# A change to a kernel

A Trainium2 kernel in raw Bass. Each change is traced through the code before it is run; then its result is given, and at the end why.

## The inputs

From the reference program:

~~~python
D_MODEL = 1024
BATCH = 1
SEQ = 256
DEPTH = 2
HEAD_DIM = 64
ATTN_SCALE = HEAD_DIM ** -0.5
ROPE_THETA = 10000.0
Q_BLOCK = 128
NEG_INF = -1e30
NORM_EPS = 1e-6
A_HEADS = D_MODEL // (4 * HEAD_DIM)
A_KV_HEADS = max(1, A_HEADS // 2)
A_WINDOW = 128
B_HEADS = D_MODEL // (4 * HEAD_DIM)
B_KV_HEADS = 1
CMP_STRIDE = 16
CMP_LEN = 2 * CMP_STRIDE
CMP_HIDDEN = 4 * HEAD_DIM
SLC_LEN = 64
SLC_TOPK = 16
NSA_WINDOW = 512
SLC_FORCED_SCORE = 1e9
C_HEAD_DIM = 128
C_HEADS = D_MODEL // (2 * C_HEAD_DIM)
CONV_WIDTH = 4
GDN_CHUNK = 64
D_FF_RAW = -(-8 * D_MODEL // 3)
D_FF = -(-D_FF_RAW // 256) * 256
A_Q = A_HEADS * HEAD_DIM
A_KV = A_KV_HEADS * HEAD_DIM
B_Q = B_HEADS * HEAD_DIM
B_KV = B_KV_HEADS * HEAD_DIM
B_GATES = 3 * B_HEADS
C_QK = C_HEADS * C_HEAD_DIM
MIX_WIDTH = A_Q + B_Q + C_QK
IN_SPLITS = (A_Q, A_KV, A_KV, B_Q, B_KV, B_KV, B_KV, B_KV, B_KV, B_KV, B_GATES, 3 * C_QK, C_QK, C_HEADS, C_HEADS)
IN_WIDTH = sum(IN_SPLITS)
N_HEADS = 16
A_HEADS_2 = 8
def setup_inputs(seed=0):
    out = dict(first_inputs(seed))
    for name, value in second_inputs(seed + 1).items():
        if name != "x":
            out[name + "_2"] = value
    return out
def setup_inputs(seed=0):
    import zlib
    import numpy as np
    out = dict(_drawn_inputs(seed))
    spreads = {}
    factors = {'attn_sinks': 5.828,
     'cmp_pe_k': 8.0,
     'cmp_pe_v': 3.861,
     'idx_k_norm_2': 3.211,
     'ffn_norm_2': 2.752,
     'conv_b_2': 2.769,
     'final_norm_2': 2.835}
    for name, (base, spread) in spreads.items():
        noise = np.random.default_rng([zlib.crc32(name.encode()), seed]).standard_normal(out[name].shape)
        drawn = base * np.exp(spread * noise) if base else spread * noise
        out[name] = jnp.asarray(drawn.astype(out[name].dtype))
    for name, factor in factors.items():
        out[name] = (out[name] * factor).astype(out[name].dtype)
    return out
~~~

## The kernel

This version passes the check below. Parts that the changes do not touch are left out, as marked.

~~~python
import concourse.bass as bass
from concourse import mybir
from contextlib import ExitStack
F32 = mybir.dt.float32
ALU = mybir.AluOpType
ACT = mybir.ActivationFunctionType
AX = mybir.AxisListType
P = 128
S = 256
QT = S // P
D = 1024
KT = D // P
HD = 64
NG = 4
L1 = 2
# ... lines 16 to 21 stand in the diff
NEG = -1e30
N_CMP = S // 16 - 1
CMP_PAIRS = 16
# ... lines 25 to 33 stand in the diff
V1W = 668
V2 = dict(norm_attn=(0, 8), norm_ffn=(8, 8), conv_w=(16, 132), conv_b=(148, 44))
V2W = 192
CN = dict(cos=(0, 256), sin=(256, 256), ident=(512, 128), rot=(640, 128), ones=(768, 128), halves=(896, 128),
          upper=(1024, 128), strict=(1152, 128), levels=(1280, 896), causal0=(2176, 128), band1=(2304, 256),
          causal1=(2560, 256), cmp_mask=(2816, 30), cmp_valid=(2846, 30), final1=(2876, 8), final2=(2884, 8),
          knorm=(2892, 1), eps=(2893, 1))
CNW = 2894
class Chain:
    def __init__(self, eng, sem):
        self.eng, self.sem, self.n = eng, sem, 0
    def mark(self, ins):
        self.n += 1
        ins.then_inc(self.sem, 1)
# ... lines 48 to 52 left out
def hybrid_then_mixture(nc, xT, c, vec1, vec2, consts, dist, table, ada, w_mix, w_tok, w_cmp, w_out, w_gu, w_dn,
                        even_in, even_tail, odd_in, w_o2, w_up2, w_dn2, y, bias_dram,
                        bias_wide):
    phases = {}
    count = dict(chunk=0, event=0, tile=0)
    chunk_end = []
    def phase(name, chunks, events, tiles):
        phases[name] = dict(n0=count["chunk"], e0=count["event"], t0=count["tile"], chunks=chunks)
        for ev in events:
            count["event"] += ev
            chunk_end.append(count["event"])
# ... lines 64 to 73 stand in the diff
    phase("even", 8, [4, 4, 2, 4, 4, 2, 4, 4], 28)
    phase("tail", 1, [3], 3)
    phase("o0", 2, [4] * 2, 8)
# ... lines 77 to 86 left out
    with ctx:
        def sb(name, shape):
            return ctx.enter_context(nc.sbuf_tensor(name, shape, F32))
        def sem(name):
            return ctx.enter_context(nc.semaphore(name))
        ring = sb("ring", [P, SLOTS, KT * CH])
# ... lines 93 to 95 left out
        v1 = sb("v1", [P, L1, V1W])
        v2 = sb("v2", [P, 2, V2W])
        cn = sb("cn", [P, CNW])
# ... lines 99 to 120 stand in the diff
                size *= n
            flat = arena[:, at:at + size]
# ... lines 123 to 140 left out
        knT = view(8704, NCH, GD)
# ... lines 142 to 149 left out
        U = view(10240, NCH, GD)
# ... lines 151 to 157 left out
        raw = view(21056, 8, S)
        dist_sb = view(21056, 2, BIAS_W)[0:33]
        tab_rows = view(21824, 2, BIAS_W)[0:16]
        rot = view(11264, 7, S)
        xpe = view(16384, 2, CMP_PAIRS * N_CMP).rearrange("p a (k n) -> p a k n", k=CMP_PAIRS)
# ... lines 163 to 172 left out
        bank = ctx.enter_context(nc.psum_tensor("bank", [P, 8, 512], F32))
        def vec(l, name):
            at, n = V1[name]
            return v1[:, l, at:at + n]
        def vec_b(l, name):
            at, n = V2[name]
            return v2[:, l, at:at + n]
        def const(name):
            at, n = CN[name]
            return cn[:, at:at + n]
        ident = const("ident")
        upper = const("upper")
        def over(ap, n):
            return ap.rearrange("p (a m) -> p a m", a=1).to_broadcast([ap.shape[0], n, ap.shape[1]])
# ... lines 187 to 197 stand in the diff
        hn_ready = sem("hn_ready")
        h_ready = sem("h_ready")
# ... lines 200 to 203 left out
        xpe_ready = sem("xpe_ready")
# ... lines 205 to 213 left out
        probs_ready = sem("probs_ready")
        trans_ready = sem("trans_ready")
        pt_ready = sem("pt_ready")
        pv_done = sem("pv_done")
        o_evac = sem("o_evac")
# ... lines 219 to 258 left out
        dve_chain = sem("dve_chain")
        act_chain = sem("act_chain")
        pool_chain = sem("pool_chain")
        units = []
# ... lines 263 to 266 left out
        LO, HI = slice(0, HD), slice(HD, P)
# ... lines 268 to 322 left out
        def evacs_before(u):
            return sum(units[i]["end"] for i in range(u))
        def key_tiles(u):
            w = units[u]["w"]
            return [(kt, min(P, w - kt * P)) for kt in range((w + P - 1) // P)]
# ... lines 328 to 336 stand in the diff
                sp.dma_start(ring[:, n % SLOTS, 0:size], src).then_inc(slot_in[n % SLOTS], 16)
            def load_phase(name, src, per_chunk, size):
                ph = phases[name]
                n0, e0, chunks = ph["n0"], ph["e0"], ph["chunks"]
                turns = (chunks - SLOTS) // SLOTS if per_chunk else 0
                for j in range(min(SLOTS, chunks)):
                    load(n0 + j, src[j], size)
                if turns > 1:
                    with sp.Fori(0, turns) as i:
                        for j in range(SLOTS):
                            sp.wait_ge(gemm_ready, i * (SLOTS * per_chunk) + e0 + per_chunk * (j + 1))
                            sp.dma_start(ring[:, (n0 + j) % SLOTS, 0:size].rearrange("p (a n) -> p a n", a=1),
                                         src[bass.ds(i * SLOTS + SLOTS + j, 1)].rearrange("a p n -> p a n"))\
                                .then_inc(slot_in[(n0 + j) % SLOTS], 16)
                    done = SLOTS * (turns + 1)
                else:
                    done = min(SLOTS, chunks)
                for j in range(done, chunks):
# ... lines 355 to 364 stand in the diff
                    sp.dma_start(bias_wide, bass.AP(tensor=bias_dram.tensor, offset=0,
                                                    ap=[[BIAS_W, 32], [0, P], [1, BIAS_W]])).then_inc(wide_out, 16)
                load_phase(f"gu{l}", w_gu[l], 4, full)
                load_phase(f"dn{l}", w_dn[l], 1, FT * P)
            sp.wait_ge(wide_out, 16)
            sp.wait_ge(gemm_freed, phases["gu1"]["t0"])
            for a in range(2):
                skewed = bass.AP(tensor=bias_wide.tensor, offset=a * 16 * P * BIAS_W + P - 1,
                                 ap=[[BIAS_W - 1, P], [P * BIAS_W, 16], [1, S]])
                sp.dma_start(bias2[:, a, :, :], skewed).then_inc(bias_in, 16)
# ... lines 375 to 387 left out
        def _(pe):
            def chunk_in(n):
                pe.wait_ge(slot_in[n % SLOTS], 16 * (n // SLOTS + 1))
# ... lines 391 to 396 left out
            def weights(n, cols):
                return ring[:, n % SLOTS, 0:KT * cols].rearrange("p (k n) -> p k n", k=KT)
            def channel_tile(out, w, col, src):
                for k in range(KT):
                    last = nc.tensor.matmul(out, w[:, k, col:col + P], src[:, k, :], start=(k == 0), stop=(k == KT - 1))
                last.then_inc(gemm_ready, 1)
            def token_tile(out, w, lo, hi, src, qt):
# ... lines 404 to 406 left out
                last.then_inc(gemm_ready, 1)
            def norm_sums(n):
                for k in range(KT):
                    if k % 2 == 0:
                        pe.wait_ge(sq_ready, 4 * n + k // 2 + 1)
# ... lines 412 to 431 stand in the diff
                    U = units[u]
                    if u >= 2:
                        pe.wait_ge(logits_done, u - 1)
                    for s in range(NG):
                        last = nc.tensor.matmul(bank[:, 2 * (u % 2) + s // 2, (s % 2) * S:(s % 2) * S + U["w"]],
                                                U["q"][s], U["k"][s], start=True, stop=True)
                    last.then_inc(scores_ready, 1)
                def transposes(u):
                    pe.wait_ge(probs_ready, u + 1)
                    if u >= 1:
                        pe.wait_ge(pt_ready, u)
# ... lines 443 to 449 stand in the diff
                    pe.wait_ge(pt_ready, u + 1)
                    if U["start"] and evacs_before(u):
                        pe.wait_ge(o_evac, evacs_before(u))
                    tiles = key_tiles(u)
                    for lo, hi, v in U["pv"]:
                        for kt, n in tiles:
                            last = nc.tensor.matmul(
# ... lines 457 to 468 stand in the diff
                u_end = stages[f"hybrid{l}"][1]
                def group(j, srcs, done):
                    if j >= 4:
                        pe.wait_ge(gt_copied, done)
                    for i, src in enumerate(srcs):
                        last = nc.tensor.transpose(bank[:, j % 4, i * P:i * P + P], src, ident)
                    last.then_inc(gt_ready, 1)
                pe.wait_ge(silu_ready, 3 * (l + 1))
# ... lines 477 to 489 stand in the diff
                    + [[qn[:, 4 * cc + i, :] for i in range(4)] for cc in range(2)] + [[qd[:, i, :] for i in range(4)]]
# ... lines 491 to 499 stand in the diff
                for lv in range(LEVELS):
                    pe.wait_ge(mb_ready, l * LEVELS + lv + 1)
                    for half in range(2):
                        if lv:
                            pe.wait_ge(x_upd, l * 2 * LEVELS + 2 * (lv - 1) + half + 1)
                        for i in range(4):
                            ch = 4 * half + i
# ... lines 507 to 512 stand in the diff
                            ch = 4 * half + i
                            if lv < LEVELS - 1:
# ... lines 515 to 539 left out
                for i in range(GH):
                    nc.tensor.matmul(bank[:, 6, i * P:i * P + P], qdT[:, i, :], st[:, i, :], start=True, stop=False)
# ... lines 542 to 547 stand in the diff
            def projection(name, src, tiles_from):
                ph = phases[name]
# ... lines 550 to 553 left out
                    channel_tile(bank[:, j % 4, 0:S], weights(ph["n0"] + j // 4, CH), (j % 4) * P, src)
            def up(name):
                ph = phases[name]
                n0, t0 = ph["n0"], ph["t0"]
                def one(j, arrived, free):
                    w = weights(n0 + j, CH)
                    pe.wait_ge(slot_in[(n0 + j) % SLOTS], arrived)
# ... lines 561 to 564 left out
                pe.wait_ge(gemm_freed, t0)
# ... lines 566 to 570 left out
            def down(name):
                ph = phases[name]
                n0, t0 = ph["n0"], ph["t0"]
                for j in range(KT):
                    chunk_in(n0 + j)
                    tile_free(name, j)
                    w = ring[:, (n0 + j) % SLOTS, 0:FT * P].rearrange("p (k n) -> p k n", k=FT)
                    for k in range(FT):
# ... lines 579 to 591 stand in the diff
                for j in range(22):
                    if j < 20:
# ... lines 594 to 598 left out
                        channel_tile(bank[:, j % 4, 0:S], weights(ph["n0"] + j // 4, CH), (j % 4) * P, h)
                        if j >= 8 and j < 14:
                            t = j - 8
                            pe.wait_ge(gemm_freed, ph["t0"] + t + 1)
# ... lines 603 to 610 left out
                        token_tile(bank[:, j % 4, :], weights(ph["n0"] + 5, CH), 0, CH, h, j - 20)
# ... lines 612 to 614 left out
                    token_tile(bank[:, (22 + qt) % 4, 0:TOKW], weights(phases[f"tok{l}"]["n0"], TOKW), 0, TOKW, h, qt)
# ... lines 616 to 705 left out
        def _(act):
            ch = Chain(act, act_chain)
            def norm_squares(n):
                for j in range(4):
                    if norm_input[n]:
                        act.wait_ge(gemm_freed, phases[norm_input[n]]["t0"] + 2 * j + 2)
# ... lines 712 to 718 left out
            def norm_shift(n, l, part):
# ... lines 720 to 726 stand in the diff
                nc.scalar.activation(dst, src, func).then_inc(gemm_freed, 1)
# ... lines 728 to 740 stand in the diff
                    if u >= 2:
                        act.wait_ge(pv_done, u - 1)
                    for kt, m in key_tiles(u):
# ... lines 744 to 752 stand in the diff
                def group(j, dst):
# ... lines 754 to 760 left out
                nc.scalar.activation(small[:, 88:92], vec(l, "a_log"), ACT.Exp).then_inc(g_fun, 1)
                act.wait_ge(g_arg, 5 * l + 2)
                nc.scalar.activation(small[:, 64:64 + NCH], small[:, 64:64 + NCH], ACT.Ln).then_inc(g_fun, 1)
                act.wait_ge(g_arg, 5 * l + 3)
                nc.scalar.activation(small[:, 128:144], small[:, 128:144], ACT.Sqrt, bias=const("eps")).then_inc(g_fun, 1)
# ... lines 766 to 796 left out
                nc.scalar.activation(small[:, 152:160], small[:, 144:152], ACT.Sqrt, bias=const("eps"), scale=1.0 / GD)\
# ... lines 798 to 805 stand in the diff
            act.wait_ge(tab_copied, 2)
            act.dma_start(bias_dram.rearrange("a h d -> h a d"), tab_rows[:, :, :]).then_inc(tab_out, 16)
            n = 0
            for l in range(L1):
# ... lines 810 to 813 left out
                e0 = phases[f"in{l}"]["e0"]
# ... lines 815 to 854 left out
            for l, name in enumerate(("even", "odd")):
# ... lines 856 to 894 left out
                with act.Fori(0, 11) as i:
# ... lines 896 to 903 left out
                    for b in range(2):
                        act.wait_ge(gemm_freed, i * 4 + ph["t0"] + 2 * b + 2)
# ... lines 906 to 909 left out
        def _(dve):
            V = nc.vector
            ch = Chain(dve, dve_chain)
            def normalise(n, scale, out, sig):
                dve.wait_ge(std_ready, n + 1)
                ch(V.reciprocal(rstd[:, :], std[:, :]))
                for k in range(KT):
                    V.scalar_tensor_tensor(out=out[:, k, :], in0=x[:, k, :], scalar=scale[:, k:k + 1], in1=rstd[:, :],
                                           op0=ALU.mult, op1=ALU.mult).then_inc(sig, 1)
# ... lines 919 to 929 stand in the diff
                        ch(V.tensor_tensor(out, out, U["sel"], ALU.add))
                    red = V.tensor_reduce(out=negm[:, b, :], in_=out, op=ALU.max, axis=AX.X, negate=True)
                    if U["sink"] is not None:
                        ch(red)
                        ch(V.scalar_tensor_tensor(out=negm[:, b, :], in0=U["sink"], scalar=-1.0, in1=negm[:, b, :],
                                                  op0=ALU.mult, op1=ALU.min))
# ... lines 936 to 945 stand in the diff
                    if U["gate"] is not None:
# ... lines 947 to 949 left out
                def evac(u):
                    U = units[u]
# ... lines 952 to 954 left out
                    for s, rows, tile in U["evac"]:
# ... lines 956 to 964 stand in the diff
                        evac(u - 1)
            def delta_net(l):
                a = small[:, 64:64 + NCH]
                relu = small[:, 72:72 + NCH]
                ea, g, gc = small[:, 88:92], small[:, 96:96 + NCH], small[:, 104:104 + NCH]
# ... lines 970 to 976 left out
                V.tensor_copy(a, small[:, 80:88]).then_inc(g_arg, 1)
# ... lines 978 to 980 left out
                V.tensor_scalar(a, a, 1.0, None, ALU.add).then_inc(g_arg, 1)
# ... lines 982 to 986 left out
                V.tensor_copy(gB, along(g, P)).then_inc(g_ready, 1)
                dve.wait_ge(gt_copied, 15 * l + 4)
                for qk in range(2):
                    ch(V.tensor_tensor(sq_tok, tok[:, qk], tok[:, qk], ALU.mult))
                    last = V.tensor_reduce(out=rqk[:, NCH * qk:NCH * qk + NCH], in_=sq_tok, op=ALU.add, axis=AX.X)
# ... lines 992 to 998 stand in the diff
                for cc in range(2):
# ... lines 1000 to 1017 left out
                ch.mark(V.tensor_tensor(kd, kn[:, 0:GH], along(ekd[:, 0:GH], GD), ALU.mult))
                V.tensor_tensor(qd, qn[:, GH:NCH], along(eg[:, GH:NCH], GD), ALU.mult).then_inc(scaled, 1)
# ... lines 1020 to 1026 stand in the diff
                V.tensor_tensor(MT, MT, over(const("strict"), NCH), ALU.mult).then_inc(mt_ready, 1)
                for lv in range(LEVELS):
                    for half in range(2):
                        hs = slice(4 * half, 4 * half + 4)
                        if lv == 0:
                            dve.wait_ge(mb_ready, l * LEVELS + 1)
                            dve.wait_ge(t1_ready, l * 2 * LEVELS + half + 1)
                            ps = bank[:, half, :].rearrange("p (a n) -> p a n", a=4)
                            V.tensor_tensor(X[:, hs], over(ident, 4), ps, ALU.subtract)
                            V.tensor_tensor(XT[:, hs], over(ident, 4), MbT[:, 0, hs], ALU.subtract).then_inc(x_upd, 1)
                        else:
                            dve.wait_ge(dx_ready, l * 2 * (LEVELS - 1) + 2 * (lv - 1) + half + 1)
                            if lv < LEVELS - 1:
                                ps = bank[:, 2 + half, :].rearrange("p (a n) -> p a n", a=4)
                                V.tensor_tensor(X[:, hs], X[:, hs], ps, ALU.subtract)
                            ps = bank[:, 4 + half, :].rearrange("p (a n) -> p a n", a=4)
# ... lines 1043 to 1051 left out
                for cc in range(2):
                    cs = slice(GH * cc, GH * cc + GH)
                    ps = bank[:, 4 + 2 * cc, :].rearrange("p (a n) -> p a n", a=4)
# ... lines 1055 to 1057 left out
                V.tensor_tensor(o_n, o_n, z.rearrange("p c (h n) -> p (c h) n", h=GH), ALU.mult).then_inc(on_ready, 1)
            def residual(name, gate):
                ph = phases[name]
                for k in range(KT):
                    dve.wait_ge(gemm_ready, ph["e0"] + k + 1)
                    ps = bank[:, k % 4, 0:S]
                    if gate is None:
                        ins = V.tensor_tensor(x[:, k, :], x[:, k, :], ps, ALU.add)
                    else:
# ... lines 1067 to 1085 stand in the diff
                    dve.wait_ge(rot_ready, 6 * l + t + 1)
                    ch.mark(V.tensor_tensor(tmp[:, 0, :], raw[:, t, :], const("cos"), ALU.mult))
                    ch(V.tensor_tensor(tmp[:, 1, :], bank[:, 4 + t % 2, 0:S], const("sin"), ALU.mult))
                    V.tensor_tensor(rot[:, t, :], tmp[:, 0, :], tmp[:, 1, :], ALU.add).then_inc(rope_done, 1)
# ... lines 1090 to 1095 stand in the diff
                    for tap in range(4):
                        if tap:
                            ch.wait()
                        for t in range(4 * part, 4 * part + 4):
                            src, wt = conv_in[:, t, tap:tap + S], cw[:, tap, t:t + 1]
                            if tap == 0:
                                ins = V.tensor_scalar(conv[:, t, :], src, wt, None, ALU.mult)
                            else:
                                ins = V.scalar_tensor_tensor(out=conv[:, t, :], in0=src, scalar=wt, in1=conv[:, t, :],
                                                             op0=ALU.mult, op1=ALU.add)
                            if tap == 3 and t % 4 == 3:
# ... lines 1107 to 1127 stand in the diff
                        dve.wait_ge(sg_ready, i * 2 + FT * l + b + 1)
                        dve.wait_ge(gemm_ready, i * 4 + ph["e0"] + 2 * b + 2)
                        V.tensor_tensor(act_T[:, bass.ds(i * 2 + b, 1), :],
# ... lines 1131 to 1137 stand in the diff
            for l, name in enumerate(("even", "odd")):
                normalise(n, vec_b(l, "norm_attn"), h, h_ready)
                if l == 0:
                    dve.wait_ge(ki_std, 1)
                    ch(V.reciprocal(rstd[:, :], std[:, :]))
                    V.scalar_tensor_tensor(out=qk2[:, 24, :], in0=qk2[:, 24, :], scalar=const("knorm"), in1=rstd[:, :],
                                           op0=ALU.mult, op1=ALU.mult).then_inc(ki_ready, 1)
                    ch(V.tensor_scalar(wi, wi, 16 ** -0.5, None, ALU.mult))
                    for i in range(QT * 4):
                        qt, g, w = i // 4, i % 4, P * (i // 4 + 1)
                        dve.wait_ge(ix_relu, i + 1)
                        for s in range(NG):
                            col = wi[:, qt, NG * g + s:NG * g + s + 1]
                            src = rel[:, i % 2, s, 0:w]
                            if g == 0 and s == 0:
                                ins = V.tensor_scalar(score[:, qt, 0:w], src, col, None, ALU.mult)
                            else:
                                ins = V.scalar_tensor_tensor(out=score[:, qt, 0:w], in0=src, scalar=col,
# ... lines 1156 to 1174 left out
                with dve.Fori(0, 11) as i:
# ... lines 1176 to 1188 left out
                    for b in range(2):
                        dve.wait_ge(sg_ready, i * 2 + FT * (L1 + l) + b + 1)
                        dve.wait_ge(gemm_freed, i * 4 + ph["t0"] + 2 * b + 2)
# ... lines 1192 to 1199 left out
        def _(pool):
            ch = Chain(pool, pool_chain)
            G = nc.gpsimd
# ... lines 1203 to 1209 stand in the diff
                    if U.get("valid") is not None:
                        ch(ins)
                        ins = G.tensor_tensor(out, out, U["valid"], ALU.mult)
                    ins.then_inc(probs_ready, 1)
            for l in range(L1):
                attention(f"hybrid{l}")
                pool.wait_ge(mt_ready, l + 1)
                for lv in range(LEVELS):
# ... lines 1218 to 1220 left out
                    G.tensor_tensor(MbT[:, lv % 2], MT, over(lm, NCH), ALU.mult).then_inc(mb_ready, 1)
# ... lines 1222 to 1254 left out
    dist = np.zeros((33, 2, BIAS_W), f)
    seen = d >= 0
    for a in range(2):
        dist[bucket[seen], a, np.nonzero(seen)[0]] = 1.0
    dist[32, 0] = np.where(seen, 0.0, NEG)
    times = ((d <= 128) * 1 + (d % 4 == 0) + (d % 16 == 0)) * seen
    dist[32, 1] = np.where(times > 0, np.log(np.maximum(times, 1)), NEG)
    return parts, dist
def kernel(**inputs):
# ... lines 1264 to 1272 left out
    def chunks(w, width):
        return np.stack([pack(w[:, c:c + width]) for c in range(0, w.shape[1], width)])
    def pairs(w):
        lo, hi = w[:, :DFF].reshape(-1, FT, P), w[:, DFF:].reshape(-1, FT, P)
        return np.stack([lo, hi], axis=2).reshape(w.shape[0], 2 * DFF)
    def wide(v):
        return np.broadcast_to(v[None, :], (P, v.size))
    w_mix, w_tok, vec1 = [], [], []
# ... lines 1281 to 1295 left out
    vec2 = []
# ... lines 1297 to 1301 left out
    parts, dist = shape_constants()
    knorm = a["idx_k_norm_2"][0]
    parts.update(final1=cols(a["final_norm"]), final2=cols(a["final_norm_2"]),
                 knorm=np.concatenate([knorm, knorm])[:, None])
    consts = np.concatenate([np.asarray(parts[n], np.float32) for n in CN], axis=1)
    table = np.concatenate([a["rel_bias_2"].reshape(32, 4, 4)[:, :, slots].reshape(32, 16), np.ones((1, 16), np.float32)])
    even = a["w_in_even_2"][0]
    wi = even[:, 4160:4176].reshape(D, 4, 4)[:, :, slots].reshape(D, 16)
    ki = even[:, 4096:4160]
# ... lines 1311 to 1317 stand in the diff
        w_dn=np.stack([chunks(a["w_down"][l], P) for l in range(L1)]),
        even_in=chunks(even[:, 0:4096], CH), even_tail=pack(np.concatenate([ki, ki, wi], axis=1)),
# ... lines 1320 to 1332 left out
~~~

## The check

Each version is built for the chip and then run in the instruction-level simulator with its race detector on. The run must end, and the outputs must be finite and agree with the reference within bounds. A version can fail by a data race, a semaphore race, a deadlock, NaN or inf, wrong values, a read of memory that it has not written, or a refusal by the build. The simulator fills memory that was never written with NaN and refuses most reads of bytes that still belong to an earlier tile.

## Change 1, to the kernel above

~~~diff
--- before.py
+++ after.py
@@ -16,6 +16,9 @@
 DFF = 2816
 FT = DFF // P
 CH = 512
+ADA_L = 6 * D // CH
+ADA = L1 * ADA_L
+ADA_FIRST = 2 * D // CH
 SLOTS = 3
 EPS = 1e-6
 SCALE = HD ** -0.5
@@ -25,9 +28,12 @@
 GH = 4
 GD = 128
 NCH = QT * GH
+DEPTH = 3
 LEVELS = 7
 TOKW = 276
 GATES, A_COL, B_COL = 256, 268, 272
+KQ_BANKS = (4, 5, 6, 3)
+MOD_COL = 256
 BIAS_W = 384
 V1 = dict(norm_mix=(0, 8), norm_ffn=(8, 8), ada_b=(16, 48), conv=(64, 48), gnorm=(112, 128), sink=(240, 4),
           a_log=(244, 4), dt=(248, 4), pe_k=(252, 16), pe_v=(268, 16), w2k=(284, 256), w2v=(540, 128))
@@ -64,10 +70,13 @@
         count["chunk"] += chunks
         count["tile"] += tiles
     for l in range(L1):
-        phase(f"ada{l}", 12, [1] * 12, 0)
+        if l == 0:
+            phase("ada_first", ADA_FIRST, [1] * ADA_FIRST, 0)
         phase(f"in{l}", 6, [4] * 5 + [2], 22)
         phase(f"tok{l}", 1, [2], 2)
         phase(f"cmp{l}", 2, [1] * 2, 0)
+        if l == 0:
+            phase("ada_rest", ADA - ADA_FIRST, [1] * (ADA - ADA_FIRST), 0)
         phase(f"out{l}", 2, [4] * 2, 8)
         phase(f"gu{l}", 11, [4] * 11, 44)
         phase(f"dn{l}", 8, [1] * 8, 8)
@@ -99,22 +108,22 @@
         c_in = sb("c_in", [P, KT])
         c_silu = sb("c_silu", [P, KT])
         table_sb = sb("table_sb", [33, 16])
-        mod = sb("mod", [P, 48])
-        gain = sb("gain", [P, 2, KT])
+        mod = sb("mod", [P, L1, 48])
+        gain = sb("gain", [P, L1, 2, KT])
         std = sb("std", [P, S])
         rstd = sb("rstd", [P, S])
         sg = sb("sg", [P, 2, S])
-        small = sb("small", [P, 640])
-        lg = sb("lg", [P, 2, NG, S])
+        small = sb("small", [P, 176])
+        lg = sb("lg", [P, DEPTH, NG, S])
         pT = sb("pT", [P, 2, QT, NG * P])
-        negm = sb("negm", [P, 2, NG])
-        sums = sb("sums", [P, 2, NG])
-        esink = sb("esink", [P, 2, NG])
-        rec = sb("rec", [P, 2, NG])
+        negm = sb("negm", [P, DEPTH, NG])
+        sums = sb("sums", [P, DEPTH, NG])
+        esink = sb("esink", [P, DEPTH, NG])
+        rec = sb("rec", [P, DEPTH, NG])
         kcT = sb("kcT", [P, N_CMP])
         vc = sb("vc", [N_CMP, HD])
         hid = sb("hid", [P, 2, 2, N_CMP])
-        arena = sb("arena", [P, 24064])
+        arena = sb("arena", [P, 23104])
         def view(at, *shape):
             size = 1
             for n in shape:
@@ -187,11 +196,13 @@
         def along(ap, n):
             return ap.rearrange("p (m a) -> p m a", a=1).to_broadcast([ap.shape[0], ap.shape[1], n])
         consts_in = sem("consts_in")
+        c_loaded = sem("c_loaded")
         slot_in = [sem(f"slot_in{s}") for s in range(SLOTS)]
         gemm_ready = sem("gemm_ready")
         gemm_freed = sem("gemm_freed")
         c_ready = sem("c_ready")
         x_ready = sem("x_ready")
+        mod_read = sem("mod_read")
         sq_ready = sem("sq_ready")
         ssq_ready = sem("ssq_ready")
         std_ready = sem("std_ready")
@@ -328,9 +339,7 @@
         block = ctx.enter_context(nc.Block())
         @block.sync
         def _(sp):
-            for dst, src in ((c_in[:, :], c), (cn[:, :], consts), (x[:, :, :], xT), (v1[:, :, :], vec1),
-                             (v2[:, :, :], vec2), (dist_sb[:, :, :], dist), (table_sb[:, :], table)):
-                sp.dma_start(dst, src).then_inc(consts_in, 16)
+            sp.dma_start(c_in[:, :], c).then_inc(c_loaded, 16)
             def load(n, src, size):
                 if n >= SLOTS:
                     sp.wait_ge(gemm_ready, chunk_end[n - SLOTS])
@@ -355,10 +364,19 @@
                     load(n0 + j, src[j], size)
             full = KT * CH
             for l in range(L1):
-                load_phase(f"ada{l}", ada[l], 1, full)
+                if l == 0:
+                    for j in range(SLOTS):
+                        load(j, ada[j], full)
+                    for dst, src in ((cn[:, :], consts), (x[:, :, :], xT), (v1[:, :, :], vec1),
+                                     (v2[:, :, :], vec2), (dist_sb[:, :, :], dist), (table_sb[:, :], table)):
+                        sp.dma_start(dst, src).then_inc(consts_in, 16)
+                    for j in range(SLOTS, ADA_FIRST):
+                        load(j, ada[j], full)
                 load_phase(f"in{l}", w_mix[l], 0, full)
                 load(phases[f"tok{l}"]["n0"], w_tok[l], KT * TOKW)
                 load_phase(f"cmp{l}", w_cmp[l], 0, full)
+                if l == 0:
+                    load_phase("ada_rest", ada[ADA_FIRST:ADA], 1, full)
                 load_phase(f"out{l}", w_out[l], 0, full)
                 if l == 0:
                     sp.wait_ge(tab_out, 16)
@@ -412,20 +430,20 @@
                     last = nc.tensor.matmul(bank[:, 7, 0:S], const("ones"), h[:, k, :],
                                             start=(k == 0), stop=(k == KT - 1))
                 last.then_inc(ssq_ready, 1)
-            def modulation(l):
-                ph = phases[f"ada{l}"]
-                pe.wait_ge(c_ready, 1)
-                with pe.Fori(0, 12 // SLOTS) as i:
-                    for j in range(SLOTS):
-                        slot = (ph["n0"] + j) % SLOTS
-                        pe.wait_ge(slot_in[slot], i * 16 + 16 * ((ph["n0"] + j) // SLOTS + 1))
-                        w = ring[:, slot, :].rearrange("p (k n) -> p k n", k=KT)
-                        for m in range(4):
-                            for k in range(KT):
-                                last = nc.tensor.matmul(bank[:, 6, bass.ds(i * 12 + 4 * j + m, 1)],
-                                                        w[:, k, m * P:m * P + P], c_silu[:, k:k + 1],
-                                                        start=(k == 0), stop=(k == KT - 1))
-                        last.then_inc(gemm_ready, 1)
+            def modulation(m):
+                nn = phases["ada_first"]["n0"] + m if m < ADA_FIRST else phases["ada_rest"]["n0"] + m - ADA_FIRST
+                chunk_in(nn)
+                w = weights(nn, CH)
+                for t in range(4):
+                    at = MOD_COL + 4 * m + t
+                    for k in range(KT):
+                        last = nc.tensor.matmul(bank[:, 7, at:at + 1], w[:, k, t * P:t * P + P], c_silu[:, k:k + 1],
+                                                start=(k == 0), stop=(k == KT - 1))
+                last.then_inc(gemm_ready, 1)
+            waiting = list(range(ADA_FIRST, ADA))
+            def fill(count):
+                for _ in range(min(count, len(waiting))):
+                    modulation(waiting.pop(0))
             def attention(name):
                 u0, u1 = stages[name]
                 def scores(u):
@@ -443,7 +461,7 @@
                     for kt, n in key_tiles(u):
                         for s in range(NG):
                             last = nc.tensor.transpose(bank[0:n, 4 + kt, s * P:s * P + P],
-                                                       lg[:, u % 2, s, kt * P:kt * P + n], ident)
+                                                       lg[:, u % DEPTH, s, kt * P:kt * P + n], ident)
                     last.then_inc(trans_ready, 1)
                 def values(u):
                     U = units[u]
@@ -457,12 +475,13 @@
                                 bank[0:HD, 6, lo * P:hi * P], v(kt), pT[0:n, u % 2, kt, lo * P:hi * P],
                                 start=U["start"] and kt == 0, stop=U["end"] and kt == tiles[-1][0])
                     last.then_inc(pv_done, 1)
-                scores(u0)
-                scores(u0 + 1)
+                for u in range(u0, u0 + DEPTH):
+                    scores(u)
                 for u in range(u0, u1):
+                    fill(1)
                     transposes(u)
-                    if u + 2 < u1:
-                        scores(u + 2)
+                    if u + DEPTH < u1:
+                        scores(u + DEPTH)
                     values(u)
             def delta_net(l):
                 g0 = 15 * l
@@ -477,13 +496,16 @@
                 pe.wait_ge(logits_done, u_end)
                 for j in range(6):
                     group(j, [conv[:, 4 * (j // 2) + hd, (j % 2) * P:(j % 2) * P + P] for hd in range(GH)], g0 + j - 3)
+                fill(1)
                 pe.wait_ge(g_ready, l + 1)
                 pe.wait_ge(pt_ready, u_end)
-                nc.tensor.matmul(bank[:, 7, 0:NCH], upper, small[:, 96:96 + NCH], start=True, stop=True)
+                pe.wait_ge(o_evac, evacs_before(u_end))
+                nc.tensor.matmul(bank[:, 6, 0:NCH], upper, small[:, 96:96 + NCH], start=True, stop=True)
                 for ch in range(NCH):
                     last = nc.tensor.matmul(bank[:, 4 + ch // 4, (ch % 4) * P:(ch % 4) * P + P], gB[:, ch, :], upper,
                                             start=True, stop=True)
                 last.then_inc(gc_ready, 1)
+                fill(2)
                 pe.wait_ge(scaled, l + 1)
                 lists = [[kb[:, 4 * cc + i, :] for i in range(4)] for cc in range(2)] \
                     + [[kn[:, 4 * cc + i, :] for i in range(4)] for cc in range(2)] \
@@ -491,9 +513,8 @@
                 for j, srcs in enumerate(lists):
                     group(6 + j, srcs, g0 + 6 + j - 3)
                 pe.wait_ge(gt_copied, g0 + 13)
-                pe.wait_ge(o_evac, evacs_before(u_end))
                 for ch in range(NCH):
-                    last = nc.tensor.matmul(bank[:, 4 + ch // 2, (ch % 2) * S:(ch % 2) * S + S], knT[:, ch, :],
+                    last = nc.tensor.matmul(bank[:, KQ_BANKS[ch // 2], (ch % 2) * S:(ch % 2) * S + S], knT[:, ch, :],
                                             kbqT[:, ch, :, :].rearrange("p a n -> p (a n)"), start=True, stop=True)
                     if ch % 2:
                         last.then_inc(kq_ready, 1)
@@ -507,6 +528,7 @@
                             last = nc.tensor.matmul(bank[:, half, i * P:i * P + P], MbT[:, lv % 2, ch, :],
                                                     X[:, ch, :] if lv else ident, start=True, stop=True)
                         last.then_inc(t1_ready, 1)
+                    fill(1)
                     for half in range(2 if lv else 0):
                         pe.wait_ge(t1_copied, l * 2 * (LEVELS - 1) + 2 * (lv - 1) + half + 1)
                         for i in range(4):
@@ -542,6 +564,7 @@
                     last = nc.tensor.matmul(bank[:, 6, i * P:i * P + P], QKT[:, GH + i, :], U[:, GH + i, :],
                                             start=False, stop=True)
                 last.then_inc(o_ready, 1)
+                fill(len(waiting))
                 pe.wait_ge(on_ready, l + 1)
                 for cc in range(2):
                     group(13 + cc, [o_n[:, GH * cc + i, :] for i in range(GH)], g0 + 13)
@@ -579,13 +602,17 @@
                         last = nc.tensor.matmul(bank[:, j % 4, 0:S], w[:, k, :], act_T[:, k, :],
                                                 start=(k == 0), stop=(k == FT - 1))
                     last.then_inc(gemm_ready, 1)
-            pe.wait_ge(consts_in, 16 * 7)
+            pe.wait_ge(c_ready, 1)
+            for m in range(ADA_FIRST):
+                modulation(m)
+            pe.wait_ge(consts_in, 16 * 6)
             for a in range(2):
                 last = nc.tensor.matmul(bank[0:16, a, 0:BIAS_W], table_sb[:, :], dist_sb[:, a, :], start=True, stop=True)
             last.then_inc(tab_ready, 1)
             n = 0
             for l in range(L1):
-                modulation(l)
+                if l == 0:
+                    pe.wait_ge(mod_read, 1)
                 norm_sums(n)
                 pe.wait_ge(tab_copied, 2)
                 ph = phases[f"in{l}"]
@@ -720,7 +747,7 @@
                 for k in range(KT):
                     act.wait_ge(hn_ready, KT * n + k + 1)
                     col = 24 * part + k
-                    nc.scalar.activation(h[:, k, :], h[:, k, :], ACT.Identity, bias=mod[:, col:col + 1])\
+                    nc.scalar.activation(h[:, k, :], h[:, k, :], ACT.Identity, bias=mod[:, l, col:col + 1])\
                         .then_inc(h_ready, 1)
             def take(e, dst, src, func=ACT.Copy):
                 act.wait_ge(gemm_ready, e + 1)
@@ -728,13 +755,13 @@
             def attention(name):
                 u0, u1 = stages[name]
                 def exps(u):
-                    U = units[u]
+                    U, b = units[u], u % DEPTH
                     act.wait_ge(logits_done, u + 1)
                     for s in range(NG):
-                        last = nc.scalar.activation(lg[:, u % 2, s, 0:U["w"]], lg[:, u % 2, s, 0:U["w"]], ACT.Exp,
-                                                    bias=negm[:, u % 2, s:s + 1], accum_out=sums[:, u % 2, s:s + 1])
+                        last = nc.scalar.activation(lg[:, b, s, 0:U["w"]], lg[:, b, s, 0:U["w"]], ACT.Exp,
+                                                    bias=negm[:, b, s:s + 1], accum_out=sums[:, b, s:s + 1])
                     if U["sink"] is not None:
-                        last = nc.scalar.activation(esink[:, u % 2, :], esink[:, u % 2, :], ACT.Exp)
+                        last = nc.scalar.activation(esink[:, b, :], esink[:, b, :], ACT.Exp)
                     last.then_inc(exps_done, 1)
                 def copy_pt(u):
                     act.wait_ge(trans_ready, u + 1)
@@ -744,9 +771,10 @@
                         last = nc.scalar.activation(pT[0:m, u % 2, kt, :], bank[0:m, 4 + kt, :], ACT.Copy)
                     last.then_inc(pt_ready, 1)
                 exps(u0)
+                exps(u0 + 1)
                 for u in range(u0, u1):
-                    if u + 1 < u1:
-                        exps(u + 1)
+                    if u + 2 < u1:
+                        exps(u + 2)
                     copy_pt(u)
             def delta_net(l):
                 g0 = 15 * l
@@ -798,8 +826,9 @@
                     .then_inc(g_fun, 1)
                 for cc in range(2):
                     group(13 + cc, mix[:, 4:8, cc * P:cc * P + P])
-            act.wait_ge(consts_in, 16 * 7)
+            act.wait_ge(c_loaded, 16)
             nc.scalar.activation(c_silu[:, :], c_in[:, :], ACT.Silu).then_inc(c_ready, 1)
+            act.wait_ge(consts_in, 16 * 6)
             act.wait_ge(tab_ready, 1)
             for a in range(2):
                 nc.scalar.activation(tab_rows[:, a, :], bank[0:16, a, 0:BIAS_W], ACT.Copy).then_inc(tab_copied, 1)
@@ -919,11 +948,11 @@
             def attention(name):
                 u0, u1 = stages[name]
                 def logits(u):
-                    U, b, w = units[u], u % 2, units[u]["w"]
+                    U, b, w = units[u], u % DEPTH, units[u]["w"]
                     dve.wait_ge(scores_ready, u + 1)
-                    if u >= 2:
-                        dve.wait_ge(trans_ready, u - 1)
-                    s_ps = bank[:, 2 * b:2 * b + 2, :].rearrange("p b (s n) -> p (b s) n", s=2)[:, :, 0:w]
+                    if u >= DEPTH:
+                        dve.wait_ge(trans_ready, u - DEPTH + 1)
+                    s_ps = bank[:, 2 * (u % 2):2 * (u % 2) + 2, :].rearrange("p b (s n) -> p (b s) n", s=2)[:, :, 0:w]
                     out = lg[:, b, :, 0:w]
                     ch(V.scalar_tensor_tensor(out=out, in0=s_ps, scalar=SCALE, in1=U["bias"], op0=ALU.mult, op1=ALU.add))
                     if U.get("sel") is not None:
@@ -936,10 +965,8 @@
                         red = V.tensor_tensor(esink[:, b, :], U["sink"], negm[:, b, :], ALU.add)
                     red.then_inc(logits_done, 1)
                 def recip(u):
-                    U, b = units[u], u % 2
+                    U, b = units[u], u % DEPTH
                     dve.wait_ge(exps_done, u + 1)
-                    if u >= 2:
-                        dve.wait_ge(probs_ready, u - 1)
                     if U["sink"] is not None:
                         ch(V.tensor_tensor(sums[:, b, :], sums[:, b, :], esink[:, b, :], ALU.add))
                     r = V.reciprocal(rec[:, b, :], sums[:, b, :])
@@ -956,9 +983,10 @@
                         last = V.tensor_copy(mix[rows, tile, U["qs"]], bank[0:HD, 6, s * P:s * P + P])
                     last.then_inc(o_evac, 1)
                 logits(u0)
+                logits(u0 + 1)
                 for u in range(u0, u1 + 1):
-                    if u + 1 < u1:
-                        logits(u + 1)
+                    if u + 2 < u1:
+                        logits(u + 2)
                     if u < u1:
                         recip(u)
                     if u > u0:
@@ -992,7 +1020,7 @@
                     ch(last)
                 V.tensor_copy(rqk, rqk).then_inc(g_arg, 1)
                 dve.wait_ge(gc_ready, l + 1)
-                ch(V.tensor_copy(gc, bank[:, 7, 0:NCH]))
+                ch(V.tensor_copy(gc, bank[:, 6, 0:NCH]))
                 for i in range(NCH):
                     ch.mark(V.tensor_scalar(Dm[:, i, :], bank[:, 4 + i // 4, (i % 4) * P:(i % 4) * P + P],
                                             gc[:, i:i + 1], 0.0, ALU.subtract, ALU.min))
@@ -1020,7 +1048,7 @@
                 ch.wait()
                 for b in range(4):
                     dve.wait_ge(kq_ready, 4 * l + b + 1)
-                    ps = bank[:, 4 + b, :].rearrange("p (i a n) -> p i a n", i=2, a=2)
+                    ps = bank[:, KQ_BANKS[b], :].rearrange("p (i a n) -> p i a n", i=2, a=2)
                     ch.mark(V.tensor_tensor(MT[:, 2 * b:2 * b + 2], ps[:, :, 0, :], Dm[:, 2 * b:2 * b + 2], ALU.mult))
                     ch.mark(V.tensor_tensor(QKT[:, 2 * b:2 * b + 2], ps[:, :, 1, :], Dm[:, 2 * b:2 * b + 2], ALU.mult))
                 ch.wait()
@@ -1067,19 +1095,27 @@
                         ins = V.scalar_tensor_tensor(out=x[:, k, :], in0=ps, scalar=gate[:, k:k + 1], in1=x[:, k, :],
                                                      op0=ALU.mult, op1=ALU.add)
                     ins.then_inc(gemm_freed, 1)
-            dve.wait_ge(consts_in, 16 * 7)
+            def modulation(l, m0, m1):
+                at = MOD_COL + 4 * ADA_L * l
+                ch(V.tensor_tensor(mod[:, l, 4 * m0:4 * m1], bank[:, 7, at + 4 * m0:at + 4 * m1],
+                                   vec(l, "ada_b")[:, 4 * m0:4 * m1], ALU.add))
+            def norm_gain(l, part):
+                return V.scalar_tensor_tensor(out=gain[:, l, part, :], in0=mod[:, l, 24 * part + 8:24 * part + 16],
+                                              scalar=1.0, in1=vec(l, ("norm_mix", "norm_ffn")[part]),
+                                              op0=ALU.add, op1=ALU.mult)
             V.memset(conv_in[:, :, 0:3], 0.0).then_inc(act_ready, 1)
             dve.wait_ge(act_ready, 1)
             n = 0
             for l in range(L1):
                 if l:
                     ch(V.memset(conv_in[:, :, 0:3], 0.0))
-                dve.wait_ge(gemm_ready, phases[f"ada{l}"]["e0"] + 12)
-                ch(V.tensor_tensor(mod[:, :], bank[:, 6, 0:48], vec(l, "ada_b"), ALU.add))
-                for part, name in enumerate(("norm_mix", "norm_ffn")):
-                    ch(V.scalar_tensor_tensor(out=gain[:, part, :], in0=mod[:, 24 * part + 8:24 * part + 16], scalar=1.0,
-                                              in1=vec(l, name), op0=ALU.add, op1=ALU.mult))
-                normalise(n, gain[:, 0, :], h, hn_ready)
+                if l == 0:
+                    dve.wait_ge(consts_in, 16 * 6)
+                    dve.wait_ge(gemm_ready, ADA_FIRST)
+                    modulation(0, 0, ADA_FIRST)
+                    norm_gain(0, 0).then_inc(mod_read, 1)
+                    dve.wait_ge(mod_read, 1)
+                normalise(n, gain[:, l, 0, :], h, hn_ready)
                 t0 = phases[f"in{l}"]["t0"]
                 for t in range(6):
                     dve.wait_ge(gemm_freed, t0 + t + 1)
@@ -1090,6 +1126,15 @@
                     dve.wait_ge(rope_done, 7 * l + t + 1)
                 V.tensor_copy(rot[LO, 6, :], rot[HI, 5, :])
                 V.tensor_copy(rot[HI, 6, :], rot[LO, 5, :]).then_inc(rope_done, 1)
+                dve.wait_ge(gemm_freed, t0 + 8)
+                for kv, pe_name in enumerate(("pe_k", "pe_v")):
+                    for two, rows in enumerate((LO, HI)):
+                        base = raw[rows, 6 + kv, :].rearrange("p (n q a) -> p a q n", q=8, a=2)[:, two]
+                        for hf in range(2):
+                            last = V.tensor_tensor(
+                                xpe[rows, kv, 8 * hf:8 * hf + 8, :], base[:, :, hf:hf + N_CMP],
+                                along(vec(l, pe_name)[rows, 8 * hf:8 * hf + 8], N_CMP), ALU.add)
+                    last.then_inc(xpe_ready, 1)
                 cw = vec(l, "conv").rearrange("p (j t) -> p j t", j=4)
                 for part in range(3):
                     dve.wait_ge(gemm_freed, t0 + 8 + 4 * part + 4)
@@ -1107,21 +1152,20 @@
                                 ins.then_inc(conv_ready, 1)
                             else:
                                 ch.mark(ins)
-                for kv, pe_name in enumerate(("pe_k", "pe_v")):
-                    for two, rows in enumerate((LO, HI)):
-                        base = raw[rows, 6 + kv, :].rearrange("p (n q a) -> p a q n", q=8, a=2)[:, two]
-                        for hf in range(2):
-                            last = V.tensor_tensor(
-                                xpe[rows, kv, 8 * hf:8 * hf + 8, :], base[:, :, hf:hf + N_CMP],
-                                along(vec(l, pe_name)[rows, 8 * hf:8 * hf + 8], N_CMP), ALU.add)
-                    last.then_inc(xpe_ready, 1)
                 dve.wait_ge(gate_exp, l + 1)
                 ch(V.tensor_scalar(small[:, 0:32], small[:, 0:32], 1.0, None, ALU.add))
                 ch(V.reciprocal(small[:, 0:32], small[:, 0:32]))
                 attention(f"hybrid{l}")
                 delta_net(l)
-                residual(f"out{l}", mod[:, 16:24])
-                normalise(n + 1, gain[:, 1, :], h, hn_ready)
+                if l == 0:
+                    dve.wait_ge(gemm_ready, phases["ada_rest"]["e0"] + ADA - ADA_FIRST)
+                    modulation(0, ADA_FIRST, ADA_L)
+                    modulation(1, 0, ADA_L)
+                    ch.mark(norm_gain(0, 1))
+                    ch.mark(norm_gain(1, 0))
+                    ch(norm_gain(1, 1))
+                residual(f"out{l}", mod[:, l, 16:24])
+                normalise(n + 1, gain[:, l, 1, :], h, hn_ready)
                 ph = phases[f"gu{l}"]
                 with dve.Fori(0, 11) as i:
                     for b in range(2):
@@ -1131,7 +1175,7 @@
                                         sg[:, b, :].rearrange("p (a n) -> p a n", a=1),
                                         bank[:, 2 * b + 1, 0:S].rearrange("p (a n) -> p a n", a=1), ALU.mult)\
                             .then_inc(gemm_freed, 2)
-                residual(f"dn{l}", mod[:, 40:48])
+                residual(f"dn{l}", mod[:, l, 40:48])
                 n += 2
             normalise(n, const("final1"), x, x_ready)
             n += 1
@@ -1203,7 +1247,7 @@
             def attention(name):
                 u0, u1 = stages[name]
                 for u in range(u0, u1):
-                    U, b, w = units[u], u % 2, units[u]["w"]
+                    U, b, w = units[u], u % DEPTH, units[u]["w"]
                     pool.wait_ge(rec_ready, u + 1)
                     out = lg[:, b, :, 0:w]
                     ins = G.tensor_tensor(out, out, along(rec[:, b, :], w), ALU.mult)
@@ -1311,7 +1355,7 @@
     arrays = dict(
         xT=a["x"][0].T.reshape(KT, P, S).transpose(1, 0, 2), c=cols(a["c"][0]),
         vec1=np.stack(vec1, axis=1), vec2=np.stack(vec2, axis=1), consts=consts, dist=dist, table=table,
-        ada=np.stack([chunks(a["ada_w"][l], CH) for l in range(L1)]), w_mix=np.stack(w_mix), w_tok=np.stack(w_tok),
+        ada=np.concatenate([chunks(a["ada_w"][l], CH) for l in range(L1)]), w_mix=np.stack(w_mix), w_tok=np.stack(w_tok),
         w_cmp=np.stack([np.stack([pack(a[n][l]) for n in ("cmp_k_w1", "cmp_v_w1")]) for l in range(L1)]),
         w_out=np.stack([chunks(a["w_out"][l], CH) for l in range(L1)]),
         w_gu=np.stack([chunks(pairs(a["w_gate_up"][l]), CH) for l in range(L1)]),
~~~

### Trace

1. Hunks in order.
 - Constants: ADA_L=12, ADA=24, ADA_FIRST=4, DEPTH=3, KQ_BANKS=(4,5,6,3), MOD_COL=256.
 - Phases: `ada_first` (4 chunks) before in0; `ada_rest` (20) after cmp0.
 - SBUF: mod and gain per layer, small 640→176, lg/negm/sums/esink/rec three deep, arena 24064→23104.
 - Semaphores c_loaded, mod_read; consts_in now counts six DMAs.
 - SP: c first, three ada chunks, constants, fourth chunk; ada_rest after cmp0.
 - PE: per-chunk modulation into bank 7 and `fill`; three scores ahead; gc to bank 6; kq bank 7→3; o_evac wait earlier.
 - ACT: c_silu on c_loaded; exps two ahead; lg index u%3.
 - DVE: logits two ahead, a probs_ready wait removed, split modulation, xpe before conv.
 - Pool: index u%3. Host: ada concatenated.

2. Chunk numbers: ada_first 0..3, in0 4..9, tok0 10, cmp0 11..12, ada_rest 13..32, out0 33..34. Does SP issue in this order? Yes. Event sums: 4, then 22+2+2, so ada_rest e0=30 and ends at 50. In `load_phase`, turns=(20-3)//3=5; j=0..2 load chunks 13..15, the loop loads src 3..17, the tail 18 and 19. Trip i=0, j=0 waits 0+30+1=31, the end of chunk 13, and refills slot 13%3=1. Last trip i=4, j=2 waits 12+30+3=45, the end of the phase's fifteenth chunk, before its eighteenth. The source slice `ada[4:24]` has exactly 20 entries. The counts agree.

3. Startup. Is anything circular? ACT waits only `c_loaded` 16, makes c_silu; PE waits `c_ready`, then chunk_in for 0..3. SP queues chunk 3 after `gemm_ready` 1, which needs chunk 0 only. The constants were issued earlier and wait on nothing. PE, ACT and DVE use `consts_in` 96 = 6*16, the total of all six, so a partial mixture of increments cannot meet it; the Trainium skill's DMA page says that only the full count means all data landed. No cycle.

4. Bank 7 at startup. PE writes columns 256..271. DVE waits gemm_ready 4, reads them, and `norm_gain(0, 0).then_inc(mod_read, 1)` follows the ch on the read. PE waits mod_read before `norm_sums(0)` writes 0:256 of the same bank. Could a start=True clear hurt earlier columns? The skill's PSUM page says that first_mm clears bits, not data, and each column's eight matmuls finish their group before another starts. mod columns 0:16 give shift and scale; gain reads 8:16. Closed.

5. The rest of modulation. Units 0 on call fill(1) each; delta_net calls 1, 2, one per level, then `fill(len(waiting))`. Whatever the unit count, all 20 are issued before PE waits on_ready. DVE waits gemm_ready 50, reads bank columns 272..351 into mod[:,0,16:48] and mod[:,1,0:48]. For l=1, `at`=256+48=304, and chunk m=12 writes 256+48=304. Then gains (0,1), (1,0), (1,1). Before residual out0 reads mod 16:24, the ch calls have waited. The next bank-7 write is norm_sums(1), gated by squares of x, which follow residual and so this read. Closed.

6. Bank 7 against other users during fills. Attention: scores banks 0..3, transposes 4..5, values 6. gc and kq moved off 7. Levels: T1 uses 0 and 1, dx uses 2..5, outputs 4 and 6. The norm's std read is ordered before the projections through h. Whether the omitted cmp or state lines touch bank 7 is undecided; the printed lines show no conflict.

7. Bank 6 for gc: values wrote it and DVE evacuated it. `pe.wait_ge(o_evac, evacs_before(u_end))` now precedes the gc matmul. DVE reads gc before producing `scaled`, and PE waits scaled before kq reaches bank 6. Bank 3 for kq: groups use j%4, and j=3, 7 and 11 hit bank 3; `gt_copied, g0 + 13` covers groups 0..12. The dx write of bank 3 comes after mt_ready through mb_ready, after all kq reads. DVE indexes the same KQ_BANKS. Closed.

8. Three-deep attention, u0=0. Scores 0 and 1 free; scores(2) waits logits_done 1. DVE issues logits 0, 1, 2, then recip(0). Middle trip u=3: `trans_ready, u - DEPTH + 1` = 1 means transposes(0) has read lg[0]. The score bank is 2*(3%2)=2; scores(3) waits logits_done 2, so unit 1's read is finished. Does PE reach scores(3) before DVE stalls on logits(3)? It needs transposes(0), which needs recip(0), already issued before logits(3). ACT exps 0, 1, 2 then copy_pt(0); exps(2) needs logits(2), which needs no transpose. values(0) follows scores(3) and needs copy_pt(0). On the last trip u+2 and u+3 are guarded on all three engines. No cycle.

9. The removed wait `probs_ready, u - 1` in recip: may rec[u%3] be overwritten while Pool reads it? recip(u) follows logits(u), which saw transposes(u-3), which waited probs_ready u-2; Pool had finished u-3. negm and sums: transposes(u-3) also implies rec_ready and so exps_done for u-3. esink is read by the same recip. pT stays two deep with `pv_done, u - 1`. All ordered. Stage boundaries continue the unit index, so u%3 stays consistent.

10. xpe moved ahead of conv. It reads raw tiles 6 and 7; the new wait `gemm_freed, t0 + 8` covers them. It writes arena 16384..16863. rot, at 11264..13055, is disjoint. Could conv_in share those bytes, with ACT now filling tiles? That view is left out; nothing printed shows it. The old order already required that conv not overlap.

11. Space and bounds. raw ends at 21056+2048=23104, exactly the arena; tab_rows ends at 22592. Printed small columns reach 160 of 176. Per partition: lg +4096, mod +192, gain +64, four small tensors +64, small −1856, arena −3840, net −1280 bytes. Fits as before.

12. The early memset of conv_in before consts_in: it is DVE's own, followed by act_ready, and reads nothing loaded. c_silu is read by PE throughout and written once. For l=1 mod and gain are already filled, and the removed gemm_ready wait guarded only the old bank-6 read. Legal operands: DVE reads one PSUM tensor in modulation, with ada_b from SBUF.

13. Weighing: no printed line yields a fault. The riskiest new access is the fill write to bank 7 during delta_net, closed by moving gc and kq to banks 6 and 3 and by the wait at 50 events; the residual risk lies in omitted bank-7 or arena users. The forecast is a pass.

Verdict before the run: it passes the check (chance of passing: 75 in 100).

### Result

The version passed the check.

## Why change 1 passed

A near version failed with a data race:

~~~text
PsumBankConflict: PSUM bank conflict (core 0): DVE READ(bank) and the earlier PE WRITE(bank) both use PSUM bank 7, partitions 0-31, and nothing orders them: the earlier instruction is PE instruction #1343 and engine DVE is only synchronized with PE instructions through #1315.
Prior Instruction I-1993 :  PE Matmult out=[dt.float32@bank_set+3931:[[4096, 128], [1, 1]]] in=[dt.float32@c_silu_set+3:[[8, 128], [1, 1]], dt.float32@ring_set+6016:[[12288, 128], [1, 128]]] start_tensor_calc=False stop_tensor_calc=False tile_size=(128, 128) tile_position=(0, 0) 
[cut]
~~~

From that version to this one:

~~~diff
--- before.py
+++ after.py
@@ -1097,6 +1097,4 @@
                     ins.then_inc(gemm_freed, 1)
             def modulation(l, m0, m1):
-                last = ADA_L * l + m1
-                dve.wait_ge(gemm_ready, phases["ada_rest"]["e0"] + last - ADA_FIRST if last > ADA_FIRST else last)
                 at = MOD_COL + 4 * ADA_L * l
                 ch(V.tensor_tensor(mod[:, l, 4 * m0:4 * m1], bank[:, 7, at + 4 * m0:at + 4 * m1],
@@ -1114,4 +1112,5 @@
                 if l == 0:
                     dve.wait_ge(consts_in, 16 * 6)
+                    dve.wait_ge(gemm_ready, ADA_FIRST)
                     modulation(0, 0, ADA_FIRST)
                     norm_gain(0, 0).then_inc(mod_read, 1)
@@ -1160,4 +1159,5 @@
                 delta_net(l)
                 if l == 0:
+                    dve.wait_ge(gemm_ready, phases["ada_rest"]["e0"] + ADA - ADA_FIRST)
                     modulation(0, ADA_FIRST, ADA_L)
                     modulation(1, 0, ADA_L)
~~~

The easiest place to break was bank 7. PE's `fill` calls write modulation columns there during attention and `delta_net(0)`, and DVE later reads them in two pieces. Line that keeps it right: `dve.wait_ge(gemm_ready, phases["ada_rest"]["e0"] + ADA - ADA_FIRST)`. That is 30+24-4 = 50, so all 20 remaining chunks are written before either read.

The near version put a wait inside DVE's `modulation`. Its call for chunks 4 to 11 had `last` = 12 and waited for 30+12-4 = 38, which proves only chunks up to 11. Its own columns, 272 to 303, were then complete, but that wait says nothing of chunks 12 to 23 in the same bank.

The message shows such a write. 3931-7·512 = 347 is column 91 after `MOD_COL`: chunk 22, t=3. `c_silu_set+3` gives k=3, and `ring_set+6016` is slot 1, where chunk 22 (n=31) sits. It is that chunk's 28th matmul and stands 28 instructions past #1315, so other waits had apparently ordered the chunks before it, and only 22 and 23 were open. The DVE instruction is not named; it is likely the read after the wait for 38, since the next call waited for 50.

The deciding rule is in the message (one bank, partitions 0-31, nothing orders them). The skill's PSUM page agrees: engines collide per bank and quadrant, disjoint columns included. After event 50, PE's next bank 7 write is `norm_sums(1)`, which needs the residual that follows the reads.

The trace in hindsight. Steps 5 and 13 decided it: the single wait for 50, ahead of both reads of columns 272 to 351, with the later `norm_sums(1)` gated by the residual. Step 5 checked columns and counts; it did not spell out that a wait for only the columns read would still conflict by bank, which the near version shows. Step 6 left open whether left-out cmp or state lines use bank 7, and step 10 whether `conv_in` shares bytes with `xpe`; the pass shows no such fault in the simulator, and the lines remain unprinted. Step 5 also rests on the left-out body of the chain's call. On a chip: not run.

To carry over. When one engine reads part of a PSUM bank that PE is filling piece by piece, check that the wait covers every PE write to that bank already free to run, not only those to the columns read.
